# A change to a kernel

A Trainium2 kernel in raw Bass. Each change is traced through the code before it is run; then its result is given, and at the end why.

## The inputs

From the reference program:

~~~python
D_MODEL = 1024
BATCH = 1
SEQ = 256
DEPTH = 2
DEC_BATCH = 1
DEC_SEQ = 256
PAST_LEN = 128
GRID_W = 64
Q_BLOCK = 128
HEAD_DIM = 64
EPS = 1e-6
A_HEADS = 8
A_KV_HEADS = 2
A_GROUP = A_HEADS // A_KV_HEADS
A_WIDTH = A_HEADS * HEAD_DIM
A_KV_WIDTH = A_KV_HEADS * HEAD_DIM
ROT_FREQS = HEAD_DIM // 4
ROPE_THETA = 10000.0
B_HEADS = 4
B_V_DIM = 2 * HEAD_DIM
B_QK_WIDTH = B_HEADS * 2 * HEAD_DIM
B_WIDTH = B_HEADS * B_V_DIM
N_BRANCHES = 2
IN_COLS = A_WIDTH + 2 * A_KV_WIDTH + 2 * B_QK_WIDTH + B_WIDTH + N_BRANCHES * D_MODEL
REL_BUCKETS = 32
REL_MAX_DIST = 128
N_EXPERTS = 16
N_GROUPS = 4
EXPERTS_PER_GROUP = N_EXPERTS // N_GROUPS
TOP_K = 2
D_FF_EXPERT = 512
kernel_name = 'hybrid_gqa_diffattn_grouped_moe_encoder'
_drawn_inputs = setup_inputs
def setup_inputs(seed: int = 0) -> dict:
    key = jax.random.key(seed)
    ks = jax.random.split(key, 32)
    f32 = jnp.float32
    def nrm(k, shape, scale):
        return jax.random.normal(k, shape, f32) * scale
    return {
        'x_prompt': nrm(ks[0], (BATCH, SEQ, D_MODEL), 1.0),
        'x_sample': nrm(ks[1], (DEC_BATCH, DEC_SEQ, D_MODEL), 1.0),
        'c_prompt': nrm(ks[2], (BATCH, D_MODEL), 1.0),
        'c_sample': nrm(ks[3], (DEC_BATCH, D_MODEL), 1.0),
        'w_ada': nrm(ks[4], (DEPTH, D_MODEL, 6 * D_MODEL), 0.5 * D_MODEL ** -0.5),
        'b_ada': nrm(ks[5], (DEPTH, 6 * D_MODEL), 0.02),
        'norm_attn': 1.0 + nrm(ks[6], (DEPTH, D_MODEL), 0.02),
        'norm_ffn': 1.0 + nrm(ks[7], (DEPTH, D_MODEL), 0.02),
        'w_in': nrm(ks[8], (DEPTH, D_MODEL, IN_COLS), D_MODEL ** -0.5),
        'q_norm_a': 1.0 + nrm(ks[9], (DEPTH, HEAD_DIM), 0.02),
        'k_norm_a': 1.0 + nrm(ks[10], (DEPTH, HEAD_DIM), 0.02),
        'lambda_q1': nrm(ks[11], (DEPTH, HEAD_DIM), 0.1),
        'lambda_k1': nrm(ks[12], (DEPTH, HEAD_DIM), 0.1),
        'lambda_q2': nrm(ks[13], (DEPTH, HEAD_DIM), 0.1),
        'lambda_k2': nrm(ks[14], (DEPTH, HEAD_DIM), 0.1),
        'subln_b': 1.0 + nrm(ks[15], (DEPTH, B_V_DIM), 0.02),
        'rel_bias': nrm(ks[16], (REL_BUCKETS, B_HEADS), 0.5),
        'w_branch_a': nrm(ks[17], (DEPTH, A_WIDTH, D_MODEL), A_WIDTH ** -0.5),
        'w_branch_b': nrm(ks[18], (DEPTH, B_WIDTH, D_MODEL), B_WIDTH ** -0.5),
        'w_out': nrm(ks[19], (DEPTH, D_MODEL, D_MODEL), D_MODEL ** -0.5),
        'w_router': nrm(ks[20], (D_MODEL, N_EXPERTS), D_MODEL ** -0.5),
        'router_bias': nrm(ks[21], (N_EXPERTS,), 0.01),
        'w_gate': nrm(ks[22], (DEPTH, N_EXPERTS, D_MODEL, D_FF_EXPERT), D_MODEL ** -0.5),
        'w_up': nrm(ks[23], (DEPTH, N_EXPERTS, D_MODEL, D_FF_EXPERT), D_MODEL ** -0.5),
        'w_down': nrm(ks[24], (DEPTH, N_EXPERTS, D_FF_EXPERT, D_MODEL), D_FF_EXPERT ** -0.5),
        'final_norm': 1.0 + nrm(ks[25], (D_MODEL,), 0.02),
    }
def setup_inputs(seed=0):
    import zlib
    import numpy as np
    out = dict(_drawn_inputs(seed))
    spreads = {}
    factors = {'norm_attn': 3.598,
     'q_norm_a': 8.0,
     'k_norm_a': 5.418,
     'lambda_q1': 3.363,
     'lambda_k1': 3.605,
     'lambda_q2': 3.302,
     'lambda_k2': 3.561,
     'subln_b': 3.761,
     'final_norm': 2.797}
    for name, (base, spread) in spreads.items():
        noise = np.random.default_rng([zlib.crc32(name.encode()), seed]).standard_normal(out[name].shape)
        drawn = base * np.exp(spread * noise) if base else spread * noise
        out[name] = __import__('jax').numpy.asarray(drawn.astype(out[name].dtype))
    for name, factor in factors.items():
        out[name] = (out[name] * factor).astype(out[name].dtype)
    return out
~~~

## The kernel

This version passes the check below. Parts that the changes do not touch are left out, as marked.

~~~python
import math
from contextlib import ExitStack
import numpy as np
import concourse.bass as bass
from concourse import mybir
F32 = mybir.dt.float32
F32R = mybir.dt.float32r
I32 = mybir.dt.int32
ALU = mybir.AluOpType
ACT = mybir.ActivationFunctionType
AX = mybir.AxisListType.X
P = 128
D = 1024
KC = D // P
SEQ = 256
GROUPS = 2
TOK = SEQ * GROUPS
TT = TOK // P
DEPTH = 2
# ... lines 20 to 26 left out
NE = 16
# ... lines 28 to 30 left out
FC = FF // P
MODS = 6
MC = MODS * KC
MAX_TILES = 2 * TOK // P + NE
TILE_ROWS = MAX_TILES * P
# ... lines 36 to 39 left out
for _name, _n in (("ident", P), ("ones", P), ("bd64", P), ("rot", P), ("tri", P), ("cos", SEQ), ("sin", SEQ),
                  ("key16", NE), ("key4", NG), ("tile_no", MAX_TILES), ("tile_at", MAX_TILES + 1), ("place", P),
# ... lines 42 to 46 left out
RING = 6
ADA = MC * P // 512
ADA_FIRST = 2 * KC // 4
SLOT = {"ada0": 1, "ada1": 2, "ada2": 0, "ada3": 3, "qa": 1, "kva": 2, "qb": 0, "kb": 3, "vb": 1}
# ... lines 51 to 58 left out
EXPERT_SLOTS = ((1, 2, 0), (3, 4, 5))
PARTS_BEFORE = 16
# ... lines 61 to 86 left out
def constants():
    c = np.zeros((P, CONST_W), np.float32)
    def put(name, value):
        at, n = CONST_COLS[name]
# ... lines 91 to 118 left out
    put("tile_no", np.broadcast_to(np.arange(MAX_TILES, dtype=np.float32), (P, MAX_TILES)))
    put("tile_at", np.broadcast_to(P * np.arange(MAX_TILES + 1, dtype=np.float32), (P, MAX_TILES + 1)))
# ... lines 121 to 148 left out
def merge_steps():
    for half in range(2):
        for gate, y in (("ga", "ya"), ("gb", "yb")):
            for j in range(4 * half, 4 * half + 4):
                yield gate, y, j
MERGE_AHEAD = 1
def merge_order():
    n = len(list(merge_steps()))
    for i in range(n + MERGE_AHEAD):
        if i < n:
            yield "gate", i
# ... lines 160 to 179 left out
def psum_uses(keys):
    turn, count, out = {}, [0] * 8, {}
    for key, ring in keys:
        k = turn.get(ring, 0)
        turn[ring] = k + 1
        bank = ring[k % len(ring)]
# ... lines 186 to 191 left out
def layer_uses(layer):
# ... lines 193 to 215 left out
    for what, i in merge_order():
        gate, y, j = steps[i]
        if what == "turn_b":
            yield ("turn_b", i), (4, 5, 6, 7)
        else:
            yield (gate if what == "gate" else y, j), (0, 1, 2, 3)
# ... lines 222 to 241 left out
def build_trunk(nc, t_in, y_prompt, y_sample):
    layer_uses_of = [psum_uses(layer_uses(layer)) for layer in range(DEPTH)]
    layer_count = layer_uses_of[DEPTH - 1][1]
# ... lines 245 to 247 left out
    with ctx:
        def sb(name, shape, dt=F32):
            return ctx.enter_context(nc.sbuf_tensor(name, shape, dt))
        def sem(name):
            return ctx.enter_context(nc.semaphore(name))
# ... lines 253 to 255 left out
        with ExitStack() as under:
            ring = [under.enter_context(nc.sbuf_tensor(f"ring{s}", [P, 4096], F32)) for s in range(RING)]
            hT = under.enter_context(nc.sbuf_tensor("hT", [P, KC, TOK], F32))
        w_lo = [sb(f"w_lo{s}", [P, 4096], F32R) for s in range(4)]
        w_hi = sb("w_hi", [P, W_BUFS, KC, P], F32R)
        x_hi = sb("x_hi", [P, KC, TOK], F32R)
        x_lo = sb("x_lo", [P, KC, TOK], F32R)
# ... lines 263 to 275 left out
        w_low = [w[:, :] for w in w_lo] + [w_hi[:, :, :, :].rearrange("p b k n -> p (b k n)"),
                                           x_hi[:, :, :].rearrange("p c t -> p (c t)")]
# ... lines 278 to 302 left out
        lam_in = part(8448, 512).rearrange("p (v l d) -> p v l d", v=4, l=DEPTH)
        lam_pr = part(8960, 256).rearrange("p (v l d) -> p v l d", v=2, l=DEPTH)
# ... lines 305 to 310 left out
        gate_rows = ring[1][:, 0:GROUPS * D].rearrange("p (g d) -> p g d", g=GROUPS)
        norm_row = ring[1][:, GROUPS * D:(GROUPS + 1) * D]
        gate_diag = ring[2][:, 0:GROUPS * D].rearrange("p (g c n) -> p g c n", g=GROUPS, c=KC)
        x_squares = ring[2][:, GROUPS * D:(GROUPS + 1) * D]
# ... lines 315 to 323 left out
        params = sb("params", [P, DEPTH, PAR_W])
# ... lines 325 to 331 left out
        lam_s = sb("lam_s", [P, 3, 2, DEPTH])
# ... lines 333 to 352 left out
        at_place = part(8192, 1024).rearrange("p (m r) -> p m r", m=2 * TT)
        row_f = part(9608, 3 * MAX_TILES).rearrange("p (w i) -> p w i", w=3)
        row_i = sb("row_i", [P, 2, MAX_TILES], I32)
        row_now = sb("row_now", [P, 2, 2], I32)
        four = sb("four", [P, 4, TT])
        ends = sb("ends", [P, 2, 8 + NE])
        by_tile = zone[0:1, 10976:10976 + MAX_TILES * NE].rearrange("p (i e) -> p i e", i=MAX_TILES)
        plan_f = sb("plan_f", [1, 4 + MAX_TILES])
        plan_i = sb("plan_i", [1, 4 + MAX_TILES], I32)
# ... lines 362 to 367 stand in the diff
            return const[0:rows, at:at + n]
        names = ["mod_ready", "ada_rows", "x_hi_ready", "x_lo_ready", "w_hi_ready", "w_lo_ready",
                 "vaT_ready", "sq_ready", "sumsq_ready", "xn_ready", "h_ready_a", "h_ready_v", "qkb_ready",
                 "v_ready", "rope_in", "rope_done",                  "oa_ready", "ob_root", "got_weighed", "mix_ready", "ob_ready", "gate_ready", "m_ready", "br_hi_ready", "br_lo_ready",
                 "o_hi_ready", "o_lo_ready", "logits_ready", "score_ready",
                 "rows_ready", "first_ready", "pick_ready", "map_ready", "index_ready",
                 "act_own", "dve_own", "plan_ready"]
        for slot in ("a0", "a1", "b"):
            names += [f"nmax_{slot}", f"exp_{slot}", f"prob_{slot}", f"pT_{slot}"]
        S = {n: sem(n) for n in names}
# ... lines 378 to 382 left out
        w_landed = [[sem(f"w_landed{par}{k}") for k in range(3)] for par in range(2)]
# ... lines 384 to 389 left out
        planned = sem("planned")
# ... lines 391 to 395 left out
        part_hi_ready = sem("part_hi_ready")
        part_lo_ready = sem("part_lo_ready")
        part_used = sem("part_used")
# ... lines 399 to 434 left out
        class Own:
            def __init__(self, eng, handle):
                self.eng, self.handle, self.n = eng, handle, 0
# ... lines 438 to 440 left out
            def last(self):
                self.eng.wait_ge(self.handle, self.n)
        def wait_full(eng, use, key):
            b, n = use[key]
            eng.wait_ge(full[b], n + 1)
            return bank[b]
        def freed(ins, use, key):
            ins.then_inc(free[use[key][0]], 1)
        def pairs_of(eng):
            eng.wait_ge(S["plan_ready"], 1)
# ... lines 451 to 456 stand in the diff
            parts = sum(PARTS.get(x, 1) for x in BLOCKS if SLOT[x] == s and TURN[x] <= TURN[b])
            eng.wait_ge(landed[s], layer * (16 * all_parts) + 16 * parts)
        def group_view(slot, b, c):
            n = W_IN[b][1] if b in W_IN else 512
            return slot[:, 0:KC * n].rearrange("p (k n) -> p k n", k=KC)[:, :, c * P:(c + 1) * P]
        def wait_h(eng, c):
            if c in SHIFT_ACT:
                eng.wait_ge(S["h_ready_a"], KC - len(SCALE_DVE) + SHIFT_ACT.index(c) + 1)
            else:
                eng.wait_ge(S["h_ready_v"], [k for k in range(KC) if k not in SHIFT_ACT].index(c) + 1)
        @block.sync
        def _(sp):
            def load(layer, b):
                dst = ring[SLOT[b]][:, :]
# ... lines 471 to 489 left out
                sp.dma_start(dst, src).then_inc(landed[SLOT[b]], 16)
            def load_rows_back(pairs, layer):
                for par in range(2):
                    sp.wait_ge(y_stored[par], pairs * 16 + 16)
                nc.sync.sem_inc(sp_passed, 1)
                for t in range(TT):
                    sp.dma_start(got_both[:, :, t, :],
                                 y_dram.rearrange("(j t p) d -> p j t d", j=2, p=P)[:, :, t, :])\
                      .then_inc(got_rows[t], 16)
            for t in range(TT):
                x_in = t_in[("x_prompt", "x_sample")[t // 2]]
                sp.dma_start(got[0][:, t, :], x_in[0, (t % 2) * P:(t % 2 + 1) * P, :]).then_inc(in_x[t], 16)
            for layer in range(DEPTH):
                sp.wait_ge(planned, layer + 1)
                nc.sync.sem_inc(sp_passed, 1)
                before = sp.value_load(plan_i[0:1, 1:2], min_val=0, max_val=DEPTH * MAX_TILES // 2)
                for b in BLOCKS:
                    if not TURN[b]:
                        par = 0 if SLOT[b] in EXPERT_SLOTS[0] else 1
                        left = LAST_PARTS[par][EXPERT_SLOTS[par].index(SLOT[b])]
                        sp.wait_ge(part_used, before * 12 + PARTS_BEFORE - left)
                        nc.sync.sem_inc(sp_passed, 1)
                    if b == "qa" and layer:
                        load_rows_back(before, layer)
                    if TURN[b]:
                        sp.wait_ge(used[SLOT[b]], layer * SLOT_BLOCKS[SLOT[b]] + TURN[b])
                    load(layer, b)
                for k, (name, s) in enumerate(zip(("w_gate", "w_up", "w_down"), EXPERT_SLOTS[0])):
                    sp.wait_ge(used[s], layer * SLOT_BLOCKS[s] + SLOT_BLOCKS[s])
                    sp.dma_start(ring[s][:, :].rearrange("p (k n) -> p k n", k=(KC, KC, FC)[k]),
                                 t_in[name][layer:layer + 1, 0, :, :].rearrange("o (k p) n -> p (o k) n", p=P))\
                      .then_inc(w_landed[0][k], 16)
                sp.wait_ge(planned, layer + 2)
                nc.sync.sem_inc(sp_passed, 1)
                done_before = sp.value_load(plan_i[0:1, 0:1], min_val=0, max_val=(DEPTH - 1) * MAX_TILES // 2)
                rest = sp.value_load(plan_i[0:1, 2:3], min_val=NE // 2 - 1, max_val=MAX_TILES // 2 - 1)
                def expert_of(tile):
                    return sp.value_load(plan_i[0:1, bass.ds(tile + 4, 1)], min_val=0, max_val=NE - 1)
                def load_weights(k, e, par):
                    name = ("w_gate", "w_up", "w_down")[k]
                    sp.dma_start(ring[EXPERT_SLOTS[par][k]][:, :].rearrange("p (k n) -> p k n", k=(KC, KC, FC)[k]),
                                 t_in[name][layer:layer + 1, bass.ds(e, 1), :, :]
                                 .rearrange("o e (k p) n -> p (o e k) n", p=P))\
# ... lines 533 to 538 stand in the diff
                    e = expert_of(p * 2 + par + 2)
                    for k, after in enumerate((0, 2, 6)):
                        sp.wait_ge(part_used, PARTS_BEFORE + at + after)
                        load_weights(k, e, par)
                with sp.Fori(0, rest) as p:
                    for par in range(2):
                        expert(p, par)
            sp.wait_ge(planned, DEPTH + 1)
            pairs = sp.value_load(plan_i[0:1, 1:2], min_val=0, max_val=DEPTH * MAX_TILES // 2)
            sp.wait_ge(part_used, pairs * 12 + PARTS_BEFORE - 12)
            nc.sync.sem_inc(sp_passed, 1)
            sp.dma_start(norm_row, t_in["final_norm"].partition_broadcast(P)).then_inc(in_norm_row, 16)
            load_rows_back(pairs, DEPTH)
            for t in range(TT):
                sp.wait_ge(y_rows, 2 * t + 2)
                out = (y_prompt, y_sample)[t // 2]
                sp.dma_start(out[0, (t % 2) * P:(t % 2 + 1) * P, :], got[0][:, t, :]).then_inc(stored, 16)
            sp.wait_ge(stored, 16 * TT)
        @block.tensor
        def _(pe):
# ... lines 559 to 566 left out
            def mm3(out, hi, lo, x_first, x_second, start, stop):
                mm(out, lo, x_first, start=start, stop=False)
                mm(out, hi, x_second, start=False, stop=False)
                return mm(out, hi, x_first, start=False, stop=stop)
            def in_group(key, n, first=False, before=0):
# ... lines 572 to 574 left out
                low = group_view(w_lo[SLOT[b]], b, c)
                for k in range(KC):
                    if first:
                        pe.wait_ge(S["x_lo_ready"], before + k + 1)
                    ins = mm3(ps[:, :], w_hi[:, n % W_BUFS, k, :], low[:, k, :], x_hi[:, k, :], x_lo[:, k, :],
# ... lines 580 to 585 left out
            def ada_rows(layer, i):
# ... lines 587 to 591 left out
                w = ring[SLOT[b]][:, :].rearrange("p (k n) -> p k n", k=KC)
# ... lines 593 to 603 left out
            nc.tensor.sem_inc(part_used, PARTS_BEFORE)
# ... lines 605 to 642 left out
            for layer in range(DEPTH):
# ... lines 644 to 662 left out
                for q in QKV_ORDER:
# ... lines 664 to 679 left out
                    elif q.startswith("vb"):
                        t = int(q[2:])
                        low = w_lo[SLOT["vb"]][:, :].rearrange("p (k n) -> p k n", k=KC)
                        ps = take(layer_use, q)
                        pe.wait_ge(S["w_lo_ready"], QKV_GROUPS)
                        for k in range(KC):
                            tok = slice(t * P, (t + 1) * P)
                            ins = mm3(ps[:, :].rearrange("p (b n) -> p b n", b=W_BUFS), x_hi[:, k, tok], x_lo[:, k, tok],
                                      w_hi[:, :, k, :], low[:, k, :].rearrange("p (b n) -> p b n", b=W_BUFS),
# ... lines 689 to 700 left out
                def pair_scores(k):
                    c, g = PAIRS[k]
                    ps = [take(layer_use, ("pair_scores", k, h)) for h in range(2)]
                    for t in range(2):
                        for h in range(2):
                            part_ = slice(h * HD, (h + 1) * HD)
# ... lines 707 to 712 left out
                def scores_b(k):
# ... lines 714 to 717 left out
                    for m in range(2):
                        part_ = slice(m * HD, (m + 1) * HD)
# ... lines 720 to 768 left out
                for what, n in merge_order():
                    gate, y, j = steps[n]
# ... lines 771 to 777 left out
                    if what == "gate":
                        b = f"{gate}{j // 4}"
                        in_group((gate, j), group_no(b, j % 4))
# ... lines 781 to 783 left out
                    if j == 0:
                        pe.wait_ge(S["o_lo_ready"], 4 if gate == "ga" else 8)
                    ps = take(layer_use, (y, j))
                    pe.wait_ge(S["br_lo_ready"], n + 1)
                    for k in range(4):
                        ins = mm3(ps[:, :], br_hi[:, n % 2, k, :], br_low[gate][:, k, j * P:(j + 1) * P],
                                  o_hi[gate][k], o_lo[gate][k], k == 0, k == 3)
# ... lines 791 to 793 left out
                for j in range(KC):
                    b = f"wo{j // 4}"
                    in_group(("out", j), OUT_GROUPS + j, first=(j == 0), before=KC)
# ... lines 797 to 831 left out
                for m in range(2 * TT):
                    ins = mm(ps[:, 0:MAX_TILES], at_place[:, m, :], in_tile[:, m, :], start=(m == 0), stop=(m == 2 * TT - 1))
                done(layer_use, "map", ins)
                before, rest = pairs_of(pe)
                def turn_rows(n, par, nth):
                    pe.wait_ge(xg_landed[par], nth * 16)
                    for c in range(KC):
                        ins = nc.tensor.transpose(bank[4 + c // 4][:, (c % 4) * P:(c % 4 + 1) * P],
                                                  xg[:, par, c * P:(c + 1) * P], K("ident"))
                    ins.then_inc(xgT_done, 1)
                def turn_act(n):
                    pe.wait_ge(a_ready, n + 2)
# ... lines 844 to 852 stand in the diff
                    for k in range(KC // 2):
                        c = h * (KC // 2) + k
                        mm(out, xg_hi[:, par, c, :], wv[:, c, :], start=(c == 0), stop=False)
                        mm(out, xg_lo[:, par, c, :], hi[:, k, :], start=False, stop=False)
                        ins = mm(out, xg_hi[:, par, c, :], hi[:, k, :], start=False, stop=(c == KC - 1))
                    ins.then_inc(part_used, 1)
                def down(par, q, at):
                    wv = w_low[EXPERT_SLOTS[par][2]].rearrange("p (k n) -> p k n", k=FC)
                    hi = part_hi[q[0]].rearrange("p (k n) -> p k n", k=FC // 2)
                    pe.wait_ge(part_lo_ready, at + 1)
                    for k in range(FC // 2):
                        f = q[1] * (FC // 2) + k
                        for half in range(2):
                            cols = slice(half * 512, half * 512 + 512)
                            out = bank[2 + half][:, :]
                            mm(out, aT_hi[:, f, :], wv[:, f, cols], start=(f == 0), stop=False)
# ... lines 869 to 880 stand in the diff
                    first = 2 + 6 * par
                    at = (before + p) * 12 + first
                    buf = [(first + i) % 4 for i in range(6)]
                    if not ends_here:
                        turn_rows(n + 1, 1 - par, before + p + 1 if par == 0 else before + p + 1 - layer)
                    pe.wait_ge(a_ready, n + 1)
                    gate_or_up(1, par, (buf[0], 0), at)
                    gate_or_up(1, par, (buf[1], 1), at + 1)
                    if not ends_here:
                        gate(n + 1, 1 - par, 0, (buf[2], at + 2))
                    turn_act(n)
                    if not ends_here:
                        gate(n + 1, 1 - par, 1, (buf[3], at + 3))
                    d = 2 if ends_here else 4
                    pe.wait_ge(aT_hi_ready, n + 1)
                    pe.wait_ge(aT_lo_ready, n + 1)
# ... lines 897 to 904 stand in the diff
                for par in range(2):
                    expert(rest, par, last=True)
            for g in range(GROUPS):
                for half in range(2):
                    ps = take(final_use, ("gate_row", g, half))
                    pe.wait_ge(diag_ready, (2 * g + half + 1) * 4)
                    for q in range(4):
                        ins = mm(ps[:, q * P:(q + 1) * P], K("ones"), gate_diag[:, g, 4 * half + q, :],
                                 start=True, stop=True)
                    done(final_use, ("gate_row", g, half), ins)
            pe.wait_ge(y_ready, (before + rest) * 2 + 3)
# ... lines 916 to 928 left out
        def _(act):
# ... lines 930 to 940 left out
            for at, name in ((34, "q_norm_a"), (36, "k_norm_a")):
                act.dma_start(rows_in[at:at + 2, 1, :].rearrange("l (two d) -> l two d", two=2),
                              t_in[name].rearrange("l (o d) -> l o d", o=1).to_broadcast([DEPTH, 2, HD]))\
# ... lines 944 to 965 left out
            def rel_bias_rows():
                for h in range(B_HEADS):
                    ps = wait_full(act, layer_use, ("bias", h))
                    freed(nc.scalar.copy(rel_rows[:, h, :], ps[:, :]), layer_use, ("bias", h))
# ... lines 970 to 980 left out
            def high_part(layer, n):
# ... lines 982 to 987 left out
                nc.scalar.copy(w_hi[:, n % W_BUFS, :, :], group_view(ring[SLOT[b]], b, c)).then_inc(S["w_hi_ready"], 1)
# ... lines 989 to 993 left out
            def norm_split():
                for c in range(KC):
                    act.wait_ge(S["xn_ready"], c + 1)
                    for g in range(GROUPS):
                        tok = slice(g * SEQ, (g + 1) * SEQ)
                        h = hT[:, c, tok]
                        if c in SCALE_DVE:
                            ins = af(x_hi[:, c, tok], h, ACT.Identity, bias=mod[:, c, g:g + 1])
                        else:
                            ins = af(h, h, ACT.Identity, bias=mod[:, c, g:g + 1], scale=mul1[:, 0, c, g:g + 1])
                    if c not in SCALE_DVE:
                        ins.then_inc(S["h_ready_a"], 1)
                        act.wait_ge(S["h_ready_a"], [k for k in range(KC) if k not in SCALE_DVE].index(c) + 1)
                        ins = nc.scalar.copy(x_hi[:, c, :], hT[:, c, :])
# ... lines 1008 to 1015 left out
            def ada_copy(i):
# ... lines 1017 to 1019 left out
                nc.scalar.copy(tmp[:, i % 2, :], ps[:, :]).then_inc(S["ada_rows"], 1)
                act.wait_ge(S["ada_rows"], i + 1)
                nc.scalar.sem_inc(free[layer_use[("ada_rows", i)][0]], 1)
            for layer in range(DEPTH):
# ... lines 1024 to 1029 left out
                if layer == 0:
                    for c in range(1, KC, 2):
                        ps = wait_full(act, use, ("back", c))
                        freed(nc.scalar.copy(xT[:, c, :], ps[:, :]), use, ("back", c))
# ... lines 1034 to 1058 left out
                for q in QKV_ORDER:
# ... lines 1060 to 1075 left out
                    elif q[:2] in ("qb", "kb"):
                        dst = (qbT if q[:2] == "qb" else kbT)[:, int(q[2:]), :]
                        ps = wait_full(act, use, q)
                        nc.scalar.copy(dst, ps[:, :]).then_inc(S["act_own"], 1)
# ... lines 1080 to 1086 left out
                def branch_high(n):
                    gate, _, j = steps[n]
                    if n >= 2:
                        wait_full(act, use, steps[n - 2][1:])
                    if j == 0:
                        wait_landed(act, layer, "br" + gate[1])
                        nc.scalar.sem_inc(passed, 1)
                    w = ring[SLOT["br" + gate[1]]][:, :].rearrange("p (k n) -> p k n", k=4)
                    nc.scalar.copy(br_hi[:, n % 2, :, :], w[:, :, j * P:(j + 1) * P]).then_inc(S["br_hi_ready"], 1)
# ... lines 1096 to 1111 left out
                def turned_copy(k, slot):
                    name = "pT_" + ("a0", "a1", "b")[slot]
                    ps = wait_full(act, use, ("turn", k, slot))
                    nc.scalar.copy(pT[slot].rearrange("p k q -> p (k q)"), ps[:, :]).then_inc(S[name], 1)
# ... lines 1116 to 1151 left out
                for c in range(4):
                    nc.scalar.copy(o_hi["ga"][c], qaT[:, c, :]).then_inc(S["o_hi_ready"], 1)
                for n, (gate, y, j) in enumerate(steps):
                    ps = wait_full(act, use, (gate, j))
# ... lines 1156 to 1164 left out
                    nc.scalar.sem_inc(free[use[(gate, j)][0]], 1)
                    if QKV_GROUPS + W_BUFS + n < OUT_GROUPS + W_BUFS:
                        high_part(layer, QKV_GROUPS + W_BUFS + n)
                    if n + 1 < len(steps):
                        branch_high(n + 1)
                for c in range(KC):
                    if c == 0:
                        wait_full(act, use, ("gb", KC - 1))
                    act.wait_ge(S["m_ready"], c + 1)
                    nc.scalar.copy(x_hi[:, c, :], mT[:, c, :]).then_inc(S["x_hi_ready"], 1)
                for c in range(KC):
                    norm_square(use, "out", c, mT)
# ... lines 1177 to 1182 stand in the diff
                act.wait_ge(S["logits_ready"], 1)
                nc.scalar.sem_inc(free[use["router"][0]], 1)
                ps = wait_full(act, use, "scores")
                af(sc[:, :, :].rearrange("p t e -> p (t e)"), ps[:, 0:TT * NE], ACT.Sigmoid).then_inc(S["score_ready"], 1)
                act.wait_ge(S["score_ready"], 1)
                nc.scalar.sem_inc(free[use["scores"][0]], 1)
                for half in range(2):
                    for t in range(TT):
                        ps = wait_full(act, use, ("rows", t, half))
                        nc.scalar.copy(rows_tok[:, t, half * 512:(half + 1) * 512], ps[:, :])\
                            .then_inc(S["rows_ready"], 1)
                        act.wait_ge(S["rows_ready"], TT * half + t + 1)
                        nc.scalar.sem_inc(free[use[("rows", t, half)][0]], 1)
                before, rest = pairs_of(act)
                def high(k, p, par, h, buf, at):
                    act.wait_ge(part_used, PARTS_BEFORE + at + 1 - len(part_hi))
                    if h == 0:
                        act.wait_ge(w_landed[par][k], (before + p) * 16 + 16)
                    nc.scalar.copy(part_hi[buf], ring[EXPERT_SLOTS[par][k]][:, h * 2048:(h + 1) * 2048])\
                        .then_inc(part_hi_ready, 1)
                def rows_high(n, par):
                    act.wait_ge(xgT_done, n + 1)
                    for half in range(2):
                        ins = nc.scalar.copy(xg_hi[:, par, 4 * half:4 * half + 4, :].rearrange("p c n -> p (c n)"),
                                             bank[4 + half][:, :])
                    ins.then_inc(xg_hi_ready, 1)
                def places(p, par):
                    first = 2 + 6 * par
                    return (before + p) * 2 + par, (before + p) * 12 + first, [(first + i) % 4 for i in range(9)]
                def expert_begin(p, par, last=False):
                    n, at, buf = places(p, par)
                    ends_here = last and par == 1
                    if not ends_here:
                        rows_high(n + 1, 1 - par)
                    act.wait_ge(part_used, PARTS_BEFORE + at)
                    af(silu[:, par, :], bank[0][:, :], ACT.Silu).then_inc(silu_ready, 1)
                    d = 2 if ends_here else 4
                    if not ends_here:
                        high(0, p + par, 1 - par, 1, buf[3], at + 3)
                    for h in range(2):
                        high(2, p, par, h, buf[d + h], at + d + h)
                def expert_end(p, par, last=False):
                    n, at, buf = places(p, par)
                    ends_here = last and par == 1
                    act.wait_ge(aT_done, n + 1)
                    nc.scalar.copy(aT_hi.rearrange("p f n -> p (f n)"), bank[6][:, :]).then_inc(aT_hi_ready, 1)
                    if not ends_here:
                        for h in range(2):
                            high(1, p + par, 1 - par, h, buf[6 + h], at + 6 + h)
                    if not last:
                        high(0, p + 1, par, 0, buf[8], at + 8)
                    act.wait_ge(part_used, PARTS_BEFORE + at + (4 if ends_here else 6))
                    act.wait_ge(y_stored[par], (before + p) * 16 + 16)
                    for half in range(2):
                        ins = nc.scalar.copy(y_row[:, par, half * 512:(half + 1) * 512], bank[2 + half][:, :])
# ... lines 1238 to 1245 stand in the diff
                for h in range(2):
                    high(1, 0, 0, h, 2 + h, before * 12 + 2 + h)
                high(0, 0, 1, 0, 0, before * 12 + 4)
                expert_begin(0, 0)
                with act.Fori(0, rest) as p:
                    silu_table()
                    expert_end(p, 0)
                    expert_begin(p, 1)
                    expert_end(p, 1)
# ... lines 1255 to 1259 left out
            for g in range(GROUPS):
                for half in range(2):
                    ps = wait_full(act, final_use, ("gate_row", g, half))
                    nc.scalar.copy(gate_rows[:, g, half * 512:(half + 1) * 512], ps[:, :])\
# ... lines 1264 to 1278 left out
            for t in range(TT):
                act.wait_ge(got_rows[t], DEPTH * 16)
# ... lines 1281 to 1287 left out
        def _(dve):
# ... lines 1289 to 1296 left out
            v.tensor_copy(plan_i[:, :], plan_f[:, :]).then_inc(planned, 1)
# ... lines 1298 to 1308 left out
            def param_columns():
                ps = wait_full(dve, layer_use, "rows0")
                at = PAR["b_ada"]
                own0.step(v.tensor_copy(params[:, :, at:at + MC], ps[:, 0:96].rearrange("p (l m) -> p l m", l=DEPTH)))
# ... lines 1313 to 1315 left out
                for name, src, n in (("norm_attn", 0, KC), ("norm_ffn", 16, KC), ("subln", 32, 1), ("q_norm", 34, 1),
                                     ("k_norm", 36, 1)):
                    own0.step(v.tensor_copy(params[:, :, PAR[name]:PAR[name] + n],
                                            ps[:, src:src + DEPTH * n].rearrange("p (l m) -> p l m", l=DEPTH)))
# ... lines 1320 to 1323 left out
                own0.step(v.tensor_tensor(params[:, :, at:at + 1].rearrange("p l o -> p (l o)"), lam_s[:, 1, 1, :],
                                          lam_s[:, 1, 0, :], ALU.subtract))
                own0.last()
                for l in range(DEPTH):
# ... lines 1328 to 1335 left out
            def add_square(own, before, c):
                if c == 0:
                    return
                dve.wait_ge(S["sq_ready"], before + c + 1)
# ... lines 1340 to 1347 left out
            def low_part(n):
                b, c = W_GROUPS[n]
                dve.wait_ge(S["w_hi_ready"], n + 1)
                v.tensor_tensor(group_view(w_lo[SLOT[b]], b, c), group_view(ring[SLOT[b]], b, c),
                                w_hi[:, n % W_BUFS, :, :].bitcast(F32), ALU.subtract).then_inc(S["w_lo_ready"], 1)
            def norm_scale(c):
                if c not in SCALE_DVE:
                    v.tensor_tensor(hT[:, c, :], xT[:, c, :], rstd[:, :], ALU.mult).then_inc(S["xn_ready"], 1)
                    return
                for g in range(GROUPS):
                    tok = slice(g * SEQ, (g + 1) * SEQ)
# ... lines 1359 to 1361 left out
            def norm_low(c):
                dve.wait_ge(S["x_hi_ready"], c + 1)
                if c not in SCALE_DVE:
                    v.tensor_tensor(x_lo[:, c, :], hT[:, c, :], x_hi[:, c, :].bitcast(F32), ALU.subtract)\
                        .then_inc(S["x_lo_ready"], 1)
                    return
                for g in range(GROUPS):
                    tok = slice(g * SEQ, (g + 1) * SEQ)
                    ins = v.scalar_tensor_tensor(x_lo[:, c, tok], hT[:, c, tok], mod[:, c, g:g + 1],
                                                 x_hi[:, c, tok].bitcast(F32), ALU.add, ALU.subtract)
# ... lines 1372 to 1422 left out
            for layer in range(DEPTH):
# ... lines 1424 to 1506 left out
                def branch_low(n):
                    gate, _, j = steps[n]
                    cols = slice(j * P, (j + 1) * P)
                    at = SLOT["br" + gate[1]]
                    dve.wait_ge(S["br_hi_ready"], n + 1)
                    v.tensor_tensor(w_lo[at][:, :].rearrange("p (k n) -> p k n", k=4)[:, :, cols],
                                    ring[at][:, :].rearrange("p (k n) -> p k n", k=4)[:, :, cols],
                                    br_hi[:, n % 2, :, :].bitcast(F32), ALU.subtract).then_inc(S["br_lo_ready"], 1)
# ... lines 1515 to 1584 left out
                def out_low(n):
                    dve.wait_ge(S["o_hi_ready"], n + 1)
                    if n < 4:
                        v.tensor_tensor(o_lo["ga"][n], qaT[:, n, :], o_hi["ga"][n].bitcast(F32), ALU.subtract)\
# ... lines 1589 to 1591 left out
                    v.scalar_tensor_tensor(o_lo["gb"][n - 4], bank[b][:, :], cur[:, PAR["subln"]:PAR["subln"] + 1],
                                           o_hi["gb"][n - 4].bitcast(F32), ALU.mult, ALU.subtract)\
# ... lines 1594 to 1608 left out
                def merged_low(c):
                    dve.wait_ge(S["x_hi_ready"], KC + c + 1)
                    v.tensor_tensor(x_lo[:, c, :], mT[:, c, :], x_hi[:, c, :].bitcast(F32), ALU.subtract)\
                        .then_inc(S["x_lo_ready"], 1)
                for n, (gate, y, j) in enumerate(steps):
# ... lines 1614 to 1631 left out
                        v.tensor_tensor(mT[:, j, :], mT[:, j, :], root[:, j % 2, :], ALU.add)\
                            .then_inc(S["m_ready"], 1)
                for c in range(4, KC):
                    merged_low(c)
                for j in range(KC):
                    add_gated(use, ("out", j), j, 0)
                    if OUT_GROUPS + W_BUFS + j < len(W_GROUPS):
                        low_part(OUT_GROUPS + W_BUFS + j)
                    if j > 0:
                        add_square(own, KC * min(layer, 1), j - 1)
# ... lines 1642 to 1647 stand in the diff
                    own.last()
                    own.step(v.tensor_tensor(tmp_, masked, four[:, 0, :].unsqueeze(2).to_broadcast([P, TT, NE]),
                                             ALU.is_equal))
                    own.last()
                    own.step(v.tensor_tensor(tmp_, tmp_, K("key16").unsqueeze(1).to_broadcast([P, TT, NE]), ALU.mult))
                    own.last()
                    own.step(v.tensor_reduce(four[:, 0, :], tmp_, AX, ALU.max))
                    own.last()
                    own.step(v.tensor_tensor(out, tmp_, four[:, 0, :].unsqueeze(2).to_broadcast([P, TT, NE]),
# ... lines 1657 to 1724 left out
                own.step(v.tensor_tensor(sm[6], end, sm[5], ALU.subtract))
# ... lines 1726 to 1747 left out
                own.step(v.tensor_tensor(reached, K("tile_at").unsqueeze(1).to_broadcast([P, 2 * TT, MAX_TILES + 1]),
                                         slot.unsqueeze(2).to_broadcast([P, 2 * TT, MAX_TILES + 1]), ALU.is_le))
                own.last()
                own.step(v.tensor_reduce(slot_place[:, 0, :], reached, AX, ALU.add))
                own.step(v.tensor_tensor(in_tile, reached[:, :, 0:MAX_TILES], reached[:, :, 1:MAX_TILES + 1],
                                         ALU.subtract))
# ... lines 1754 to 1756 left out
                own.step(v.tensor_tensor(in_tile, in_tile, K("tok_no").unsqueeze(2).to_broadcast([P, 2 * TT, MAX_TILES]),
# ... lines 1758 to 1762 left out
                own.step(v.tensor_tensor(by_tile[:, :, :], end[0:1, :].unsqueeze(1).to_broadcast([1, MAX_TILES, NE]),
                                         K("tile_no", 1).unsqueeze(2).to_broadcast([1, MAX_TILES, NE]), ALU.is_le))
# ... lines 1765 to 1767 left out
                own.step(v.tensor_reduce(plan_f[:, 4:4 + MAX_TILES], by_tile[:, :, :], AX, ALU.add))
                own.step(v.tensor_copy(plan_i[:, 2:3], plan_f[:, 3:4]))
                own.last()
                own.step(v.tensor_scalar(plan_f[:, 4:4 + MAX_TILES], plan_f[:, 4:4 + MAX_TILES], float(NE - 1), None,
                                         ALU.min))
                own.step(v.tensor_copy(plan_f[:, 2:3], plan_i[:, 2:3]))
# ... lines 1774 to 1776 left out
                v.tensor_copy(plan_i[:, :], plan_f[:, :]).then_inc(S["plan_ready"], 1)
                dve.wait_ge(S["plan_ready"], 1)
                v.sem_inc(planned, 1)
                ps = wait_full(dve, use, "map")
                own.step(v.tensor_scalar(row_f[:, 0, :], ps[:, 0:MAX_TILES], 0.5, 8.0 * TOK, ALU.is_lt, ALU.mult))
                own.last()
                own.step(v.scalar_tensor_tensor(row_f[:, 1, :], ps[:, 0:MAX_TILES], -1.0, row_f[:, 0, :], ALU.add, ALU.add))
# ... lines 1784 to 1791 left out
                    own.step(v.tensor_tensor(wide[:, 1 + j, :, :], pick[:, j, :, :], sc[:, :, :], ALU.mult))
                own.last()
                for j in range(2):
                    own.step(v.tensor_reduce(gw[:, j, :], wide[:, 1 + j, :, :], AX, ALU.add))
                own.last()
                own.step(v.tensor_tensor(four[:, 1, :], gw[:, 0, :], gw[:, 1, :], ALU.add))
                own.last()
                own.step(v.reciprocal(four[:, 2, :], four[:, 1, :]))
                own.last()
                for j in range(2):
                    own.step(v.tensor_tensor(gw[:, j, :], gw[:, j, :], four[:, 2, :], ALU.mult))
                own.last()
                before, rest = pairs_of(dve)
                def low(k, par, h, buf, at):
                    dve.wait_ge(part_hi_ready, at + 1)
                    cols = slice(h * 2048, (h + 1) * 2048)
                    v.tensor_tensor(w_low[EXPERT_SLOTS[par][k]][:, cols], ring[EXPERT_SLOTS[par][k]][:, cols],
                                    part_hi[buf].bitcast(F32), ALU.subtract)\
                        .then_inc(part_lo_ready, 1)
                def rows_low(n, par):
                    dve.wait_ge(xg_hi_ready, n + 1)
                    for half in range(2):
                        at = (slice(None), par, slice(4 * half, 4 * half + 4), slice(None))
                        ins = v.tensor_tensor(xg_lo[at].rearrange("p c n -> p (c n)"), bank[4 + half][:, :],
                                              xg_hi[at].rearrange("p c n -> p (c n)").bitcast(F32), ALU.subtract)
                    ins.then_inc(xg_lo_ready, 1)
                def expert(p, par, last=False):
                    n = (before + p) * 2 + par
                    ends_here = last and par == 1
                    first = 2 + 6 * par
                    at = (before + p) * 12 + first
                    buf = [(first + i) % 4 for i in range(9)]
                    if not ends_here:
                        rows_low(n + 1, 1 - par)
                        low(0, 1 - par, 1, buf[3], at + 3)
                    d = 2 if ends_here else 4
                    low(2, par, 0, buf[d], at + d)
                    dve.wait_ge(part_used, PARTS_BEFORE + at + 2)
                    dve.wait_ge(silu_ready, n + 2)
                    v.tensor_tensor(act_rows, bank[1][:, :], silu[:, par, :], ALU.mult).then_inc(a_ready, 1)
                    low(2, par, 1, buf[d + 1], at + d + 1)
                    dve.wait_ge(aT_hi_ready, n + 1)
                    v.tensor_tensor(aT_lo.rearrange("p f n -> p (f n)"), bank[6][:, :],
                                    aT_hi.rearrange("p f n -> p (f n)").bitcast(F32), ALU.subtract)\
                        .then_inc(aT_lo_ready, 1)
                    if not ends_here:
                        for h in range(2):
# ... lines 1839 to 1846 stand in the diff
                low(0, 1, 0, 0, before * 12 + 4)
                with dve.Fori(0, rest) as p:
                    for par in range(2):
                        expert(p, par)
                for par in range(2):
                    expert(rest, par, last=True)
            dve.wait_ge(part_used, (before + rest) * 12 + (PARTS_BEFORE + 12 - 8))
            for g in range(GROUPS):
                for c in range(KC):
                    v.tensor_scalar(gate_diag[:, g, c, :], K("ident"), mod[:, 5 * KC + c, g:g + 1], None, ALU.mult)\
# ... lines 1857 to 1864 left out
            def scaled_rows(t):
# ... lines 1866 to 1868 left out
                for half in range(2):
                    ps = wait_full(dve, final_use, ("x_tok", t, half))
                    cols = slice(half * 512, (half + 1) * 512)
                    v.scalar_tensor_tensor(got[0][:, t, cols], ps[:, :], four[:, 0, t:t + 1], norm_row[:, cols],
# ... lines 1873 to 1881 left out
        def _(pool):
# ... lines 1883 to 1887 left out
            for layer in range(DEPTH):
# ... lines 1889 to 1913 left out
                before, rest = pairs_of(pool)
# ... lines 1915 to 1919 left out
                def expert(p, par, last=False):
                    n = (before + p) * 2 + par
# ... lines 1922 to 1929 left out
                    pool.wait_ge(y_sent[par], (before + p) * 16 + 16)
# ... lines 1931 to 1954 left out
~~~

## The check

Each version is built for the chip and then run in the instruction-level simulator with its race detector on. The run must end, and the outputs must be finite and agree with the reference within bounds. A version can fail by a data race, a semaphore race, a deadlock, NaN or inf, wrong values, a read of memory that it has not written, or a refusal by the build. The simulator fills memory that was never written with NaN and refuses most reads of bytes that still belong to an earlier tile.

## Change 1, to the kernel above

~~~diff
--- before.py
+++ after.py
@@ -362,6 +362,8 @@
         x_lo_flat = x_lo[:, :, :].rearrange("p c t -> p (c t)")
         part_hi = [x_lo_flat[:, 0:2048], x_lo_flat[:, 2048:4096],
                    part_r(0, 2048), part_r(2048, 2048)]
+        x_hi_flat = x_hi[:, :, :].rearrange("p c t -> p (c t)")
+        gate_hi_first = [x_hi_flat[:, 0:2048], x_hi_flat[:, 2048:4096]]
         bank = [ctx.enter_context(nc.psum_tensor(f"bank{b}", [P, 512], F32)) for b in range(8)]
         def K(name, rows=P):
             at, n = CONST_COLS[name]
@@ -451,6 +453,9 @@
             before = eng.value_load(plan_i[0:1, 0:1], min_val=0, max_val=(DEPTH - 1) * MAX_TILES // 2)
             rest = eng.value_load(plan_i[0:1, 2:3], min_val=NE // 2 - 1, max_val=MAX_TILES // 2 - 1)
             return before, rest
+        def pairs_until(eng, layer):
+            eng.wait_ge(planned, layer + 1)
+            return eng.value_load(plan_i[0:1, 1:2], min_val=0, max_val=(DEPTH - 1) * MAX_TILES // 2)
         def wait_landed(eng, layer, b):
             s = SLOT[b]
             all_parts = sum(PARTS.get(x, 1) for x in BLOCKS if SLOT[x] == s)
@@ -533,6 +538,8 @@
                       .then_inc(w_landed[par][k], 16)
                 e1 = expert_of(1)
                 for k in range(3):
+                    if k == 2:
+                        sp.wait_ge(part_used, PARTS_BEFORE + done_before * 12 + 2)
                     load_weights(k, e1, 1)
                 def expert(p, par):
                     at = (done_before + p) * 12 + 2 + 6 * par
@@ -844,9 +851,9 @@
                     for f in range(FC):
                         ins = nc.tensor.transpose(bank[6][:, f * P:(f + 1) * P], act_rows[:, f * P:(f + 1) * P], K("ident"))
                     ins.then_inc(aT_done, 1)
-                def gate_or_up(k_, par, q, at):
+                def gate_or_up(k_, par, q, at, buffers=part_hi):
                     wv = w_low[EXPERT_SLOTS[par][k_]].rearrange("p (k n) -> p k n", k=KC)
-                    hi = part_hi[q[0]].rearrange("p (k n) -> p k n", k=KC // 2)
+                    hi = buffers[q[0]].rearrange("p (k n) -> p k n", k=KC // 2)
                     h = q[1]
                     pe.wait_ge(part_lo_ready, at + 1)
                     out = bank[k_][:, :]
@@ -869,12 +876,12 @@
                             mm(out, aT_lo[:, f, :], hi[:, k, cols], start=False, stop=False)
                             ins = mm(out, aT_hi[:, f, :], hi[:, k, cols], start=False, stop=(f == FC - 1))
                     ins.then_inc(part_used, 1)
-                def gate(n, par, h, at):
+                def gate(n, par, h, at, buffers=part_hi):
                     if h == 0:
                         pe.wait_ge(xg_hi_ready, n + 1)
                         pe.wait_ge(xg_lo_ready, n + 1)
                         pe.wait_ge(silu_ready, n + 1)
-                    gate_or_up(0, par, (at[0], h), at[1])
+                    gate_or_up(0, par, (at[0], h), at[1], buffers)
                 def expert(p, par, last=False):
                     n = (before + p) * 2 + par
                     ends_here = last and par == 1
@@ -897,8 +904,8 @@
                     pe.wait_ge(y_ready, n + 1)
                     down(par, (buf[d], 0), at + d)
                     down(par, (buf[d + 1], 1), at + d + 1)
-                gate(before * 2, 0, 0, (0, before * 12))
-                gate(before * 2, 0, 1, (1, before * 12 + 1))
+                gate(before * 2, 0, 0, (0, before * 12), gate_hi_first)
+                gate(before * 2, 0, 1, (1, before * 12 + 1), gate_hi_first)
                 with pe.Fori(0, rest) as p:
                     for par in range(2):
                         expert(p, par)
@@ -1177,6 +1184,11 @@
                     if OUT_GROUPS + W_BUFS + c < len(W_GROUPS):
                         high_part(layer, OUT_GROUPS + W_BUFS + c)
                 norm_root(use, 1)
+                earlier = pairs_until(act, layer)
+                act.wait_ge(w_landed[0][0], earlier * 16 + 16)
+                for h in range(2):
+                    nc.scalar.copy(gate_hi_first[h], ring[EXPERT_SLOTS[0][0]][:, h * 2048:(h + 1) * 2048])\
+                        .then_inc(part_hi_ready, 1)
                 norm_shift()
                 ps = wait_full(act, use, "router")
                 nc.scalar.copy(logits, ps[0:NE, :]).then_inc(S["logits_ready"], 1)
@@ -1238,8 +1250,6 @@
                     ins.then_inc(y_ready, 1)
                 def silu_table():
                     af(warm[:, 0:1], eps[:, 0:1], ACT.Silu)
-                for h in range(2):
-                    high(0, 0, 0, h, h, before * 12 + h)
                 act.wait_ge(h2_out, layer * (16 * TT) + 16 * TT)
                 nc.scalar.sem_inc(passed, 1)
                 rows_high(before * 2, 0)
@@ -1642,6 +1652,13 @@
                 add_square(own, KC * min(layer, 1), KC - 1)
                 norm_rstd(own, use, 1)
                 norm_apply(own)
+                earlier = pairs_until(dve, layer)
+                first_gate = EXPERT_SLOTS[0][0]
+                for h in range(2):
+                    dve.wait_ge(part_hi_ready, earlier * 12 + h + 1)
+                    cols = slice(h * 2048, (h + 1) * 2048)
+                    v.tensor_tensor(w_low[first_gate][:, cols], ring[first_gate][:, cols], gate_hi_first[h].bitcast(F32),
+                                    ALU.subtract).then_inc(part_lo_ready, 1)
                 def best(src, masked, out, tmp_):
                     own.last()
                     own.step(v.tensor_reduce(four[:, 0, :], masked, AX, ALU.max))
@@ -1839,8 +1856,6 @@
                             low(1, 1 - par, h, buf[6 + h], at + 6 + h)
                     if not last:
                         low(0, par, 0, buf[8], at + 8)
-                for h in range(2):
-                    low(0, 0, h, h, before * 12 + h)
                 rows_low(before * 2, 0)
                 for h in range(2):
                     low(1, 0, h, 2 + h, before * 12 + 2 + h)
~~~

### Trace

1. The diff, hunk by hunk.
 - Names: `x_hi_flat` and `gate_hi_first`, two 2048-column F32R halves of `x_hi`.
 - `pairs_until`: waits `planned >= layer + 1` and loads `plan_i[1]`.
 - SP: before the load of `w_down` for tile 1 (slot 5), a wait `part_used >= PARTS_BEFORE + done_before * 12 + 2`.
 - PE: `gate_or_up` and `gate` take `buffers`; the two leading gate calls pass `gate_hi_first`.
 - ACT: parts 0 and 1 are copied after `norm_root(use, 1)`, before `norm_shift()`; the old two `high(0, 0, 0, ...)` calls go.
 - DVE: the low halves of parts 0 and 1 follow `norm_apply(own)`; the old two `low(0, 0, h, h, ...)` calls go.

2. Where `x_hi` lies. `ring` and `hT` are made under the inner `ExitStack`, which closes before `w_lo`, `w_hi`, `x_hi` and `x_lo` are allocated. Ring slots take 6 x 16 KiB and `hT` 16 KiB. Then `w_lo` takes 4 x 16, `w_hi` 16 (it serves as a 4096-column slot), `x_hi` 16 and `x_lo` 16. So `w_low[s]` lies on `ring[s]`, `x_hi` on `ring[5]`, and `x_lo` on `hT`. This explains the move: `part_hi[0]` and `part_hi[1]` lie on `hT`, which the second norm still needs, while `x_hi` is idle then.

3. Is `x_hi` still read when ACT overwrites it? Its late readers are `merged_low` on DVE and the out projection `in_group(("out", j), ...)` on PE. ACT runs `norm_square` for all eight out columns and then `norm_root`, which needs the sum over the eighth. That sum depends on the out bank with j=7, completed after every read of `x_hi`; PE matmuls complete in program order by the Trainium skill's TensorE page. `merged_low(c)` precedes the out matmuls through `x_lo_ready`. The inner waits of `norm_root` are not printed, but its value depends on that output.

4. Who next writes those bytes? There are three candidates.
 - SP's load into slot 5. It now waits for `PARTS_BEFORE + done_before*12 + 2`. With done_before=0 and PARTS_BEFORE=16 the value is 18, reached only when both leading gates have incremented `part_used` on their last matmul. That closes the write-after-read.
 - DVE's `low(2, 1, ...)` into `w_low[5]`. In pair 0, par 1, first=8, so its index is 12, or 10 in the last form. The matching `high` needs `part_used >= 16 + 12 + 1 - 4 = 25` (23 in the last form), above 18.
 - The Fori load of slot 5, at=8 and after=6, waits for 30.
 Slots 3 and 4 are loaded as before and do not touch `x_hi`.

5. Does the new SP wait close a cycle? PE's leading gates need `xg_hi_ready`, `xg_lo_ready`, `silu_ready` and parts 0 and 1 in `part_lo_ready`. None needs w_down of tile 1. The first wait in SP's `expert(0, 0)` is 16 + done_before*12 + 2 + 0, the same 18, so the new wait only brings that one forward by one DMA. Slot 5's weights are first read at index 10 or 12, later on. No cycle.

6. Is `earlier` equal to the later `before`? At layer 0 SP uses the same `plan_i[1]` after `planned >= 1` as its count of earlier pairs, hence 0. After the last layer's plan the closing code reads `plan_i[1]` as the running pair total. With rest=7, layer 0 has 8 pairs; at layer 1 `earlier`=8 and `before`=8. The bound `(DEPTH-1)*MAX_TILES//2` is 12, and pairs run from 8 to 12. In bounds.

7. Landing counts. `w_landed[0][0]` gets one 16 before the loop and `rest` more: 8*16=128 for layer 0. At layer 1 ACT waits for 144, the new first load. At layer 0 it waits for 16. The next increment needs `part_used` past the first gates, which need ACT's copies and DVE's lows, so no other increment can meet the wait.

8. Can ACT block for ever on the earlier landing? SP issues that DMA after the layer's BLOCKS and `used[1]` at its final count, before it waits on `planned >= layer + 2`, so the plan is not required. Whether any slot-1 block or late ada block is consumed after the second norm is in left-out PE lines. The printed out projection is complete by then, and the printed expert section begins with the map. No printed edge makes `used[1]` wait on ACT's router work.

9. Part counts. A layer of 8 pairs issues 2 leading parts, 10 more to each pair's boundary, and ends at (before+rest)*12+8+4 = (before+rest+1)*12. At layer 1, `part_hi_ready` is therefore 96; DVE waits for 97 and 98, ACT having made them. `part_lo_ready` likewise goes to 97 and 98, matching PE's at+1. Then come up parts 2 and 3 in both streams, then 4. The order is unchanged: 0, 1, 2, 3, 4.

10. Removed waits. The old `high(0,...)` waited for `part_used >= 16 + before*12 - 3` and -2; they protected `part_hi[0]` and `[1]`, no longer written there. Index 4 now first writes `part_hi[0]`, on `hT`. It waits for `part_used >= 17 + before*12`, and ACT has already passed all eight `("rows", t, half)` banks, the PE's transposed reads of the normed rows. Index 5 waits for 18 + before*12. Previously parts 0 and 1 could overwrite `hT` at this same program point, so the moved copies only delay it.

11. Low writes. DVE subtracts in place on slot 1 after each ACT copy of the same half: `part_hi_ready` of `earlier*12 + h + 1`. ACT's second copy reads columns 2048 to 4095, disjoint from DVE's first half. SP reloads slot 1 only at part_used 18 or more, after PE's reads. `bitcast(F32)` on an F32R half and the SBUF operands are legal forms already used by `low`.

12. Is the `plan_i` read raced by its next DVE write? ACT's value load precedes its Sigmoid with `score_ready`, and the plan derives from those scores; DVE's own load precedes its writes in order. The increment of `planned` to layer+2 follows the same chain, so ACT's wait for layer+1 is ordered before it. At layer 0 `v.tensor_copy(...).then_inc(planned, 1)` supplies the first value.

13. Does `norm_shift` or the router write `x_hi`? Their bodies are left out; the printed split form belongs to the attention norm, and `rows_low`/`rows_high` use `xg`. DVE and ACT do not cross-wait: `norm_apply` precedes DVE's wait, and ACT's copies need only the weights and a finished `norm_root`. No deadlock appears there.

14. Weighing. No fault is found. The riskiest access is the borrowed `x_hi`, which shares bytes with ring slot 5; `sp.wait_ge(part_used, PARTS_BEFORE + done_before * 12 + 2)` closes it. The leftover doubt is the unseen order of slot-1 uses and any hidden view of `x_hi`. The forecast is that the version passes.

Verdict before the run: it passes the check (chance of passing: 86 in 100).

### Result

The version passed the check.

## Why change 1 passed

A near version failed with a data race:

~~~text
RaceCondition: Single-core race (core 0)
WRITE(hT) without proper synchronization with prior op WRITE(x_lo) which is Activation instruction #308, but this WRITE is only synchronized with Activation instructions through #307.
Prior Instruction I-6617 : ACT TensorCopy wait:S[w_landed00]>=R[Activation_tmp_6614] out=[dt.float32r@x_lo_set:[[4096, 128], [1, 2048]]] in=[dt.float32@ring1_set:[[4096, 128], [1, 2048]]]  update:S[part_hi_ready]++1
Current Instruction I-8883 : DVE TensorTensor wait:S[dve_own]>=128 out=[dt.float32@hT_set:[[4096, 128], [1, 512]]] in=[dt.float32@xT_set:[[4096, 128], [1, 512]], dt.float32@rstd_set:[[512, 128], [1, 512]]] op=AluOpType.mult  update:S[xn_ready]++1
~~~

From that version to this one (the hunks that bear on the fault; 2 others are left out):

~~~diff
--- before.py
+++ after.py
@@ -363,4 +363,6 @@
         part_hi = [x_lo_flat[:, 0:2048], x_lo_flat[:, 2048:4096],
                    part_r(0, 2048), part_r(2048, 2048)]
+        x_hi_flat = x_hi[:, :, :].rearrange("p c t -> p (c t)")
+        gate_hi_first = [x_hi_flat[:, 0:2048], x_hi_flat[:, 2048:4096]]
         bank = [ctx.enter_context(nc.psum_tensor(f"bank{b}", [P, 512], F32)) for b in range(8)]
         def K(name, rows=P):
@@ -537,4 +539,6 @@
                 e1 = expert_of(1)
                 for k in range(3):
+                    if k == 2:
+                        sp.wait_ge(part_used, PARTS_BEFORE + done_before * 12 + 2)
                     load_weights(k, e1, 1)
                 def expert(p, par):
@@ -848,7 +852,7 @@
                         ins = nc.tensor.transpose(bank[6][:, f * P:(f + 1) * P], act_rows[:, f * P:(f + 1) * P], K("ident"))
                     ins.then_inc(aT_done, 1)
-                def gate_or_up(k_, par, q, at):
+                def gate_or_up(k_, par, q, at, buffers=part_hi):
                     wv = w_low[EXPERT_SLOTS[par][k_]].rearrange("p (k n) -> p k n", k=KC)
-                    hi = part_hi[q[0]].rearrange("p (k n) -> p k n", k=KC // 2)
+                    hi = buffers[q[0]].rearrange("p (k n) -> p k n", k=KC // 2)
                     h = q[1]
                     pe.wait_ge(part_lo_ready, at + 1)
@@ -873,10 +877,10 @@
                             ins = mm(out, aT_hi[:, f, :], hi[:, k, cols], start=False, stop=(f == FC - 1))
                     ins.then_inc(part_used, 1)
-                def gate(n, par, h, at):
+                def gate(n, par, h, at, buffers=part_hi):
                     if h == 0:
                         pe.wait_ge(xg_hi_ready, n + 1)
                         pe.wait_ge(xg_lo_ready, n + 1)
                         pe.wait_ge(silu_ready, n + 1)
-                    gate_or_up(0, par, (at[0], h), at[1])
+                    gate_or_up(0, par, (at[0], h), at[1], buffers)
                 def expert(p, par, last=False):
                     n = (before + p) * 2 + par
@@ -901,6 +905,6 @@
                     down(par, (buf[d], 0), at + d)
                     down(par, (buf[d + 1], 1), at + d + 1)
-                gate(before * 2, 0, 0, (0, before * 12))
-                gate(before * 2, 0, 1, (1, before * 12 + 1))
+                gate(before * 2, 0, 0, (0, before * 12), gate_hi_first)
+                gate(before * 2, 0, 1, (1, before * 12 + 1), gate_hi_first)
                 with pe.Fori(0, rest) as p:
                     for par in range(2):
@@ -1180,14 +1184,10 @@
                     if OUT_GROUPS + W_BUFS + c < len(W_GROUPS):
                         high_part(layer, OUT_GROUPS + W_BUFS + c)
-                def high(k, p, par, h, buf, at):
-                    act.wait_ge(part_used, PARTS_BEFORE + at + 1 - len(part_hi))
-                    if h == 0:
-                        act.wait_ge(w_landed[par][k], (earlier + p) * 16 + 16)
-                    nc.scalar.copy(part_hi[buf], ring[EXPERT_SLOTS[par][k]][:, h * 2048:(h + 1) * 2048])\
-                        .then_inc(part_hi_ready, 1)
                 norm_root(use, 1)
                 earlier = pairs_until(act, layer)
+                act.wait_ge(w_landed[0][0], earlier * 16 + 16)
                 for h in range(2):
-                    high(0, 0, 0, h, h, earlier * 12 + h)
+                    nc.scalar.copy(gate_hi_first[h], ring[EXPERT_SLOTS[0][0]][:, h * 2048:(h + 1) * 2048])\
+                        .then_inc(part_hi_ready, 1)
                 norm_shift()
                 ps = wait_full(act, use, "router")
@@ -1647,13 +1653,11 @@
                 norm_rstd(own, use, 1)
                 norm_apply(own)
-                def low(k, par, h, buf, at):
-                    dve.wait_ge(part_hi_ready, at + 1)
+                earlier = pairs_until(dve, layer)
+                first_gate = EXPERT_SLOTS[0][0]
+                for h in range(2):
+                    dve.wait_ge(part_hi_ready, earlier * 12 + h + 1)
                     cols = slice(h * 2048, (h + 1) * 2048)
-                    v.tensor_tensor(w_low[EXPERT_SLOTS[par][k]][:, cols], ring[EXPERT_SLOTS[par][k]][:, cols],
-                                    part_hi[buf].bitcast(F32), ALU.subtract)\
-                        .then_inc(part_lo_ready, 1)
-                earlier = pairs_until(dve, layer)
-                for h in range(2):
-                    low(0, 0, h, h, earlier * 12 + h)
+                    v.tensor_tensor(w_low[first_gate][:, cols], ring[first_gate][:, cols], gate_hi_first[h].bitcast(F32),
+                                    ALU.subtract).then_inc(part_lo_ready, 1)
                 def best(src, masked, out, tmp_):
                     own.last()
~~~

The move copies parts 0 and 1 before `norm_shift()`. By then `norm_apply(own)` is filling `hT`, whose bytes are `x_lo`, and so also those of `part_hi[0]` and `part_hi[1]`.

The near version copied there. Its message names the pair: I-6617, an ACT copy of 2048 columns into `x_lo_set` that waits on `w_landed00`, and I-8883, a DVE multiply into `hT_set` that updates `xn_ready`. DVE was synchronized with ACT only through #307; the copy is #308. Likely #307 belongs to `norm_root`, after which both engines run on unordered.

In this version the same copies go to `gate_hi_first`, on `x_hi`, whose out-projection reads have ended by then. The leading gates read the same name through `buffers`.

This opens one new danger: `x_hi` lies on ring slot 5, which receives tile 1's `w_down`. `sp.wait_ge(part_used, PARTS_BEFORE + done_before * 12 + 2)` holds that load until both leading gates have counted their last matmul. Dropping that wait was not run. The original kernel was safe because its copies stood after the row copies, when the norm was over.

The deciding rule comes from the code and the message: bytes that have two names need an ordering edge between their users on different engines where one of them writes. The pass is the simulator's and settles nothing about the chip.

The trace in hindsight. The forecast was right. Steps 2 to 4 decided it: the `hT` overlap that forces the move, the idle `x_hi`, and the SP wait of 18 at layer 0.

Step 9 is false in "10 more to each pair's boundary". A looped pair adds 12 parts and only the last adds 10, so with `rest` = 7 the count is 2 + 84 + 10 = 96. The 97 and 98 that follow stand.

Steps 3, 8, 10 and 13 rested partly on left-out lines: the waits in `norm_root`, the last uses of slot 1, the transposes behind `rows_tok`, and the second norm's body. The pass settles, for the simulated run, the doubts about slot 1 and a hidden view of `x_hi`.

To carry over. When a copy is moved earlier into a buffer that shares bytes with another tensor, check every user of those bytes on the other engines at the new point. If another buffer is borrowed instead, find the next DMA into its bytes and the wait that holds it until the borrower's last read.
